# A change to a kernel

A Trainium2 kernel in Tile. Each change is traced through the code before it is run; then its result is given, and at the end why.

## The inputs

From the reference program:

~~~python
D_MODEL = 2048
BATCH = 1
SEQ = 128
DEPTH = 2
DEC_BATCH = 1
DEC_SEQ = 128
PAST_LEN = 128
GRID_W = 64
HEAD_DIM = 128
NA_HEADS = 4
GQA_Q_HEADS = 8
GQA_KV_HEADS = 2
GQA_GROUP = GQA_Q_HEADS // GQA_KV_HEADS
DIFF_HEADS = 4
DIFF_QK_DIM = HEAD_DIM // 2
NA_KH = 8
NA_KW = 16
NA_QC = NA_KW
NA_CB = 2 * NA_KW
Q_BLOCK = 128
D_FF = 4 * D_MODEL
ROPE_THETA = 10000.0
EPS = 1e-6
N_MOD = 6
NEG_BIG = -1e30
NA_W = NA_HEADS * HEAD_DIM
GQA_QW = GQA_Q_HEADS * HEAD_DIM
GQA_KVW = GQA_KV_HEADS * HEAD_DIM
DIFF_W = DIFF_HEADS * HEAD_DIM
D_IN = 3 * NA_W + GQA_QW + 2 * GQA_KVW + 3 * DIFF_W
D_MIX = NA_W + GQA_QW + DIFF_W
IN_SPLITS = (NA_W, 2 * NA_W, 3 * NA_W,
             3 * NA_W + GQA_QW,
             3 * NA_W + GQA_QW + GQA_KVW,
             3 * NA_W + GQA_QW + 2 * GQA_KVW,
             3 * NA_W + GQA_QW + 2 * GQA_KVW + DIFF_W,
             3 * NA_W + GQA_QW + 2 * GQA_KVW + 2 * DIFF_W)
kernel_name = "hybrid_diffusion_prefix_trunk_step"
~~~

The reference program's inputs, by name, type and shape:

~~~text
x_prompt: float32 [1, 128, 2048]
x_sample: float32 [1, 128, 2048]
c: float32 [1, 2048]
cache_na_k: float32 [1, 2, 128, 4, 128]
cache_na_v: float32 [1, 2, 128, 4, 128]
cache_gqa_k: float32 [1, 2, 128, 2, 128]
cache_gqa_v: float32 [1, 2, 128, 2, 128]
cache_diff_k: float32 [1, 2, 128, 4, 128]
cache_diff_v: float32 [1, 2, 128, 4, 128]
c_ctx: float32 [2048]
w_ada: float32 [2, 2048, 12288]
b_ada: float32 [2, 12288]
norm_g: float32 [2, 4, 2048]
w_in: float32 [2, 2048, 4608]
w_out: float32 [2, 2048, 2048]
na_rpb: float32 [2, 4, 15, 31]
gqa_q_g: float32 [2, 128]
gqa_k_g: float32 [2, 128]
diff_lam: float32 [2, 4, 64]
diff_g: float32 [2, 128]
w_up: float32 [2, 2048, 8192]
w_down: float32 [2, 8192, 2048]
~~~

## The kernel

This version passes the check below. Parts that the changes do not touch are left out, as marked.

~~~python
import math
from contextlib import ExitStack
import numpy as np
import concourse.bass as bass
import concourse.tile as tile
from concourse import mybir
from concourse._compat import with_exitstack
F32 = mybir.dt.float32
F32R = mybir.dt.float32r
AF = mybir.ActivationFunctionType
ALU = mybir.AluOpType
AX = mybir.AxisListType
PSUM = bass.MemoryType.PSUM
DRAM = bass.MemoryType.DRAM
L = 2
D = 2048
P = 128
# ... lines 18 to 33 stand in the diff
        for ab, pos in enumerate((t // 64, t % 64)):
            ang = (pos.astype(np.float32)[:, None] * inv[None, :]).astype(np.float32)
            cs, sn = np.cos(ang).astype(np.float32), np.sin(ang).astype(np.float32)
            o = 2 * half * ab
            c[:, co + o:co + o + half] = cs
            c[:, co + o + half:co + o + 2 * half] = cs
            c[:, so + o:so + o + half] = -sn
# ... lines 41 to 44 left out
    c[:, C_MK:C_MK + 64] = np.where((kc >= ws) & (kc < ws + 16), np.float32(0.0), np.float32(NEG))
    return c
@with_exitstack
def trunk(ctx: ExitStack, tc: tile.TileContext, I, O):
    nc = tc.nc
    pe, act, dve, pool = nc.tensor, nc.scalar, nc.vector, nc.gpsimd
    const = ctx.enter_context(tc.tile_pool(name="const", bufs=1))
    wp = ctx.enter_context(tc.tile_pool(name="wp", bufs=1))
    sp = ctx.enter_context(tc.tile_pool(name="sp", bufs=1))
    ps = ctx.enter_context(tc.tile_pool(name="ps", bufs=1, space=PSUM))
    dp = ctx.enter_context(tc.tile_pool(name="dp", bufs=1, space=DRAM))
# ... lines 56 to 65 stand in the diff
    hf = const.tile([P, 8], F32, name="hf")
    mods = [[const.tile([P, KT, 2], F32, name=f"mod{l}_{i}") for i in range(4)] for l in range(L)]
# ... lines 68 to 74 stand in the diff
        dve.tensor_scalar(out, ss, 1.0 / n, EPS, ALU.mult, ALU.add)
        pool.tensor_tensor(out, out, hf[:, 0:width], ALU.pow)
# ... lines 77 to 92 stand in the diff
    def ada_mm(l, sec, blk, kq, raw):
        if kq == 0:
            ada_live["ps"] = ps.tile([P, 512], F32, tag="ada", bufs=1, name="ada")
        pa = ada_live["ps"]
        for g in range(4):
            pe.matmul(pa[32 * g:32 * g + 32, :], sT[:, 4 * kq + g, :], raw[:, g * 512:(g + 1) * 512],
                      start=(kq == 0), stop=(kq == 3), tile_position=(0, 32 * g))
        if kq == 3:
            pt = sb([P, 512], "pt")
            act.activation(pt, pa, AF.Copy)
            fast.append(ada_post(l, sec, blk, pt))
    gcs = {}
    def ada_post(l, sec, blk, pt):
        if sec in (2, 5):
            w = 0 if sec == 2 else 1
# ... lines 108 to 124 stand in the diff
            for j in range(4):
                tr(m[:, j * P:(j + 1) * P], pt[:, j * P:(j + 1) * P])
            yield
            w = 0 if sec < 3 else 1
            is_sc = sec in (1, 4)
            dst = mods[l][2 * w + (0 if is_sc else 1)]
            red = st1[:, 0:8].rearrange("p (j v) -> p j v", v=2)
            dve.tensor_reduce(red, m.rearrange("p (j g c) -> p j c g", g=4, c=32)[:, :, 0:2, :], AX.X, ALU.add)
            k0 = 4 * blk
            for v in range(2):
                b = baT[:, l, 16 * sec + k0:16 * sec + k0 + 4]
                o = dst[:, k0:k0 + 4, v]
                if is_sc:
                    dve.scalar_tensor_tensor(o, red[:, :, v], 1.0, b, ALU.add, ALU.add)
                    dve.tensor_tensor(o, o, ngT[:, l, 2 * w, k0:k0 + 4], ALU.mult)
# ... lines 140 to 252 stand in the diff
            return tiles[k // 4][:, k % 4, p, s * P:(s + 1) * P]
        return f
    def rope(v, heads, d):
# ... lines 256 to 263 stand in the diff
        v5 = v.rearrange("p (h a i k) -> p h a i k", h=heads, a=2, i=2)
        u5 = u[:, 0:w].rearrange("p (h a i k) -> p h a i k", h=heads, a=2, i=2)
        sv = cs[:, so:so + d].rearrange("p (a i k) -> p a i k", a=2, i=2)
        for i in range(2):
            sbc = sv[:, :, i, :].unsqueeze(1).to_broadcast([P, heads, 2, hd])
            dve.tensor_tensor(u5[:, :, :, i, :], v5[:, :, :, 1 - i, :], sbc, ALU.mult)
        dve.tensor_tensor(v, t[:, 0:w], u[:, 0:w], ALU.add)
# ... lines 271 to 277 stand in the diff
        yield
        rstd(r[:, 0:2 * heads], r[:, 0:2 * heads], P, 2 * heads)
        yield
        for s in range(2):
            for h in range(heads):
                c = slice(h * P, (h + 1) * P)
                i = s * heads + h
                dve.scalar_tensor_tensor(v[:, s, c], v[:, s, c], r[:, i:i + 1], g, ALU.mult, ALU.mult)
    def transposed(dst, src, n, scale=None):
        m = psm()
        for j in range(n):
            tr(m[:, j * P:(j + 1) * P], src[:, j * P:(j + 1) * P])
        yield
        mv = m[:, 0:n * P].rearrange("p (j q) -> p j q", j=n)
# ... lines 292 to 298 stand in the diff
        hi = sub[:, :, 0, s * P:(s + 1) * P]
        act.activation(hi, mv, AF.Copy)
        dve.tensor_tensor(sub[:, :, 1, s * P:(s + 1) * P], mv, hi.bitcast(F32), ALU.subtract)
    def softmax_unit(s, qT, kT, vs, sub, bias):
        nch = 1 + s
        keys = P * nch
        wk = sb([P, 2, 4, 256], "big", 5)
        pr, pT = wk[:, 0], wk[:, 1].rearrange("p h k -> p (h k)").rearrange("p (c n) -> p c n", c=2)
        hb = 4 // nch
        nm, sm = st2(), st2()
# ... lines 309 to 316 left out
        for b in range(nch):
            mv = ms[b].rearrange("p (h k) -> p h k", k=keys)
            if bias and s == 1:
                dve.tensor_tensor(mv[:, :, 0:P], mv[:, :, 0:P], biasB[:, b * hb:(b + 1) * hb, :], ALU.add)
            dve.tensor_reduce(nm[:, b * hb:(b + 1) * hb], mv, AX.X, ALU.max, negate=True)
        yield
        for b in range(nch):
            for i in range(hb):
                h = b * hb + i
                act.activation(pr[:, h, 0:keys], ms[b][:, i * keys:(i + 1) * keys], AF.Exp, bias=nm[:, h:h + 1],
                               accum_out=sm[:, h:h + 1])
        yield
        dve.reciprocal(sm[:, 0:4], sm[:, 0:4])
        for h in range(4):
            dve.tensor_scalar(pr[:, h, 0:keys], pr[:, h, 0:keys], sm[:, h:h + 1], None, ALU.mult)
        yield
        ms = []
        for c in range(nch):
            m = psm()
            ms.append(m)
            for h in range(4):
                tr(m[:, h * P:(h + 1) * P], pr[:, h, c * P:(c + 1) * P])
        yield
        for c in range(nch):
            if c == 0:
                act.activation(pT[:, c], ms[c], AF.Copy)
# ... lines 343 to 346 left out
        if vs(0, None) is not None:
# ... lines 348 to 350 left out
            for h in range(4):
                for c in range(nch):
                    pe.matmul(m[:, h * P:(h + 1) * P], vs(c, h), pT[:, c, h * P:(h + 1) * P],
                              start=(c == 0), stop=(c == nch - 1))
        yield
        split_out(sub, s, m)
    def gqa(l, stq, stk, oT):
# ... lines 358 to 366 stand in the diff
        yield from transposed(kT[:, 0:2, :], stk[:, 0, 0, 0:256], 2)
        yield from transposed(kT[:, 4:8:2, :], stk[:, 1, 0, 0:256], 2)
        yield from transposed(kT[:, 5:9:2, :], ck[:, 0:256], 2)
        for n in range(2):
            yield from head_norm(stq[:, :, n, :], 4, qg)
            rope(stq[:, 1, n, :], 4, 128)
            yield
            qT = [sb([P, 4, P], "qT", 2) for _ in range(2)]
            for s in range(2):
                yield from transposed(qT[s], stq[:, s, n, :], 4, P ** -0.5)
            for s in range(2):
# ... lines 378 to 380 left out
                        return kT[:, n, :]
                    return kT[:, 4 + 2 * n:6 + 2 * n, :].rearrange("p c k -> p (c k)")
                def vf(c, h):
                    if c == 0:
                        return stk[:, s, 0, 256 + n * P:256 + (n + 1) * P]
                    return cv[:, n * P:(n + 1) * P]
                yield from softmax_unit(s, qT[s], kf, vf, oT[1 + n], False)
# ... lines 388 to 395 stand in the diff
        yield from transposed(kT[:, 0:4, :], st01[:, 0, 1, :], 4)
        yield from transposed(kv[:, :, 0, :], st01[:, 1, 1, :], 4)
        yield from transposed(kv[:, :, 1, :], ck, 4)
        qT = [sb([P, 4, P], "qT", 2) for _ in range(2)]
        for s in range(2):
            yield from transposed(qT[s], st01[:, s, 0, :], 4, P ** -0.5)
        for s in range(2):
# ... lines 403 to 407 left out
            def vf(c, h):
                if h is None:
                    return None
                if c == 0:
                    return st2_[:, s, 0, h * P:(h + 1) * P]
                return cv[:, h * P:(h + 1) * P]
            yield from softmax_unit(s, qT[s], kf, vf, oT[0], True)
    def diff(l, stq, stkv, oT):
# ... lines 416 to 423 stand in the diff
        kT = sb([P, 12, P], "kT")
        kv = kT[:, 4:12, :].rearrange("p (h c) k -> p h c k", c=2)
        yield from transposed(kT[:, 0:4, :], stkv[:, 0, 0, :], 4)
        yield from transposed(kv[:, :, 0, :], stkv[:, 1, 0, :], 4)
        yield from transposed(kv[:, :, 1, :], ck, 4)
        qT = [sb([P, 4, P], "qT", 2) for _ in range(2)]
        for s in range(2):
            yield from transposed(qT[s], stq[:, s, 1, :], 4, 64 ** -0.5)
        for s in range(2):
# ... lines 433 to 436 left out
            wk = sb([P, 2, 4, 256], "big", 5)
            pr = [wk[:, 0], wk[:, 1]]
            for b in range(nch):
                ms = [psm() for _ in range(2)]
                for i in range(hb):
                    h = b * hb + i
                    for mp in range(2):
                        r = slice(64 * mp, 64 * mp + 64)
# ... lines 445 to 448 left out
                nm, sm = st2(), st2()
                for mp in range(2):
                    mv = ms[mp].rearrange("p (h k) -> p h k", k=keys)
                    dve.tensor_reduce(nm[:, 4 * mp:4 * mp + hb], mv, AX.X, ALU.max, negate=True)
                yield
                for mp in range(2):
                    for i in range(hb):
                        act.activation(pr[mp][:, b * hb + i, 0:keys], ms[mp][:, i * keys:(i + 1) * keys], AF.Exp,
                                       bias=nm[:, 4 * mp + i:4 * mp + i + 1],
                                       accum_out=sm[:, 4 * mp + i:4 * mp + i + 1])
# ... lines 459 to 461 left out
                dve.tensor_scalar(sm[:, 4:4 + hb], sm[:, 4:4 + hb], lam, None, ALU.mult)
                for i in range(hb):
                    h = b * hb + i
                    dve.tensor_scalar(pr[1][:, h, 0:keys], pr[1][:, h, 0:keys], sm[:, 4 + i:5 + i], None, ALU.mult)
                    dve.scalar_tensor_tensor(pr[0][:, h, 0:keys], pr[0][:, h, 0:keys], sm[:, i:i + 1],
                                             pr[1][:, h, 0:keys], ALU.mult, ALU.subtract)
# ... lines 468 to 470 left out
            for c in range(nch):
                m = psm()
                ms.append(m)
                for h in range(4):
                    tr(m[:, h * P:(h + 1) * P], pr[0][:, h, c * P:(c + 1) * P])
            yield
            for c in range(nch):
                if c == 0:
                    act.activation(pT[:, c], ms[c], AF.Copy)
                else:
                    dve.tensor_copy(pT[:, c], ms[c])
            yield
            m = psm()
            for h in range(4):
                hc = slice(h * P, (h + 1) * P)
                for c in range(nch):
                    v = stkv[:, s, 1, hc] if c == 0 else cv[:, hc]
# ... lines 488 to 499 stand in the diff
            yield
            m = psm()
            for h in range(4):
                tr(m[:, h * P:(h + 1) * P], o[:, h * P:(h + 1) * P])
            yield
            split_out(oT[3], s, m)
# ... lines 506 to 515 stand in the diff
        r = st2()
        dve.tensor_reduce(r[:, 0:2], pv, AX.X, ALU.add)
# ... lines 518 to 532 stand in the diff
    fast, slow = [], []
    def step_list(lst, n):
        for _ in range(n):
            if not lst:
                return
            try:
                next(lst[0])
# ... lines 540 to 545 left out
    def call(fn):
        items.append(("call", fn))
    def ada_items(l, secblks):
        return [("ada", I["w_ada"][l, sec * 4 + blk, kq], (l, sec, blk, kq)) for sec, blk in secblks for kq in range(4)]
    def modblocks(w):
        return [(3 * w + i, f) for f in range(4) for i in range(2)]
    def gateblocks(w):
        return [(3 * w + 2, b) for b in range(4)]
    def weave(trunk_items, fill, tail=0):
        nf = len(fill) - tail
        nt = sum(1 for i in trunk_items if i[0] == "t")
        t = used = 0
        for it in trunk_items:
            items.append(it)
            if it[0] == "t":
                t += 1
                while used < nf and used * nt < t * nf:
                    items.append(fill[used])
                    used += 1
        items.extend(fill[used:])
    def tchunks(src, base, n, grp, kts_of, pre=None):
        out = []
        for c in range(n):
            kts = kts_of(c)
# ... lines 570 to 584 stand in the diff
            S["oT"] = [sb([P, 4, 2, 256], "big", 5, F32R) for _ in range(4)]
        def start_gqa(S=S, l=l):
            S["g_gqa"] = gqa(l, S["34"], S["56"], S["oT"])
            slow.append(S["g_gqa"])
        def start_diff(S=S, l=l):
            S["g_diff"] = diff(l, S["56"], S["78"], S["oT"])
            slow.append(S["g_diff"])
        def start_na(S=S, l=l):
            S["g_na"] = na(l, S["01"], S["2"], S["oT"])
            slow.append(S["g_na"])
        xl = lhs_of(XT)
        k2 = lambda c: [2 * c, 2 * c + 1]
# ... lines 597 to 641 stand in the diff
            rest += tchunks(I["w_out"][l], 8 * nh, 8, Group(2, KT, o_lhs(), wout_done(nh)), ko, need)
        weave(rest, fill, 3)
        def after_attn(S=S, l=l):
            drain_fast()
            new_xt()
            residual(S["rows"], ssA[0], False)
# ... lines 648 to 668 stand in the diff
                c = slice(nt * 512, (nt + 1) * 512)
                rw = M["rows"][s]
                if q == 0:
# ... lines 672 to 679 stand in the diff
            return f
        rest = []
# ... lines 682 to 694 stand in the diff
        call(after_mlp)
    def drain_fast():
        while fast:
            step_list(fast, 1)
    chunks = [it for it in items if it[0] != "call"]
    raws = {}
    state = {"dma": 0, "live": 0, "split": 0}
    subs = [(i, j) for i, it in enumerate(chunks) if it[0] == "t" for j in range(2)]
    sub_no = {}
    for k, v in enumerate(subs):
        sub_no[v] = k
    splits = {}
    def issue():
        while state["dma"] < len(chunks) and state["live"] < NRAW:
            i = state["dma"]
            r = wp.tile([P, 2048], F32, tag="raw", bufs=NRAW, name="raw")
# ... lines 711 to 714 left out
    def split_to(k):
        while state["split"] <= min(k, len(subs) - 1):
# ... lines 717 to 720 left out
            wh = wp.tile([P, 1024], F32R, tag="wh", bufs=NW, name="wh")
            wl = wp.tile([P, 1024], F32R, tag="wl", bufs=NW, name="wl")
            act.activation(wh, r, AF.Copy)
            dve.tensor_tensor(wl, r, wh.bitcast(F32), ALU.subtract)
            splits[(i, j)] = (wh, wl)
# ... lines 726 to 731 left out
    for it in items:
        if it[0] == "call":
            it[1]()
            continue
        issue()
        if it[0] == "ada":
            l, sec, blk, kq = it[2]
            r = raws.pop(ci)
            ada_mm(l, sec, blk, kq, r)
            state["live"] -= 1
            issue()
            step_list(fast, 1)
# ... lines 744 to 753 stand in the diff
    drain_fast()
def _f(a):
    return np.ascontiguousarray(a)
def _layout(v):
    g = {}
    g["consts"] = _consts()
    g["xp"] = _f(v["x_prompt"].reshape(P, D))
    g["xs"] = _f(v["x_sample"].reshape(P, D))
    g["cT"] = _f(np.stack([v["c_ctx"].reshape(KT, P).T, v["c"].reshape(KT, P).T], 1))
    ba, ng = v["b_ada"], v["norm_g"]
    g["baT"] = _f(ba.reshape(L, 96, P).transpose(2, 0, 1))
    g["ngT"] = _f(ng.reshape(L, 4, KT, P).transpose(3, 0, 1, 2))
# ... lines 766 to 772 stand in the diff
    g["qg"], g["kg"], g["dg"] = _f(v["gqa_q_g"]), _f(v["gqa_k_g"]), _f(v["diff_g"])
    g["lam"] = _f(v["diff_lam"].reshape(L, 256))
    g["rpb"] = _f(v["na_rpb"][:, :, 6:9, :].reshape(L, 12, 31))
    for a, b in (("c_na_k", "cache_na_k"), ("c_na_v", "cache_na_v"), ("c_gqa_k", "cache_gqa_k"),
                 ("c_gqa_v", "cache_gqa_v"), ("c_diff_k", "cache_diff_k"), ("c_diff_v", "cache_diff_v")):
        g[a] = _f(v[b].reshape(L, P, -1))
    def tiles(w, kt):
        l, k, n = w.shape
        return w.reshape(l, k // (P * kt), kt, P, n).transpose(0, 1, 3, 2, 4).reshape(l, k // (P * kt), P, kt * n)
    wa = v["w_ada"].reshape(L, 4, 4, P, 24, 512).transpose(0, 4, 1, 3, 2, 5)
    g["w_ada"] = _f(wa.reshape(L, 24, 4, P, 2048))
    wi = v["w_in"]
    g["w_in"] = _f(np.concatenate(
        [tiles(wi[:, :, o:o + 1024], 2) for o in (1536, 2560, 3584, 0)] + [tiles(wi[:, :, 1024:1536], 4)], 1))
    wo = np.concatenate([v["w_out"][:, 512:], v["w_out"][:, :512]], 1)
    g["w_out"] = _f(np.concatenate([tiles(wo[:, :, o:o + 1024], 2) for o in (0, 1024)], 1))
    g["w_up"] = _f(np.concatenate([tiles(v["w_up"][:, :, o:o + 512], 4) for o in range(0, 8192, 512)], 1))
    g["w_down"] = _f(np.concatenate(
        [tiles(v["w_down"][:, k:k + 2048, o:o + 1024], 2) for k in range(0, 8192, 2048) for o in (0, 1024)], 1))
    return g
# ... lines 793 to 800 stand in the diff
    nc = bacc.Bacc("TRN2", target_bir_lowering=False, num_devices=1)
    arrays = {k + "_in": a for k, a in _layout({k: np.asarray(a) for k, a in inputs.items()}).items()}
    I = {k[:-3]: nc.dram_tensor(k, a.shape, mybir.dt.from_np(a.dtype), kind="ExternalInput").ap()
         for k, a in arrays.items()}
    O = {k: nc.dram_tensor(k + "_out", s, F32, kind="ExternalOutput").ap() for k, s in _OUTS.items()}
    with tile.TileContext(nc) as tc:
        build(tc, I, O)
    r = run_bass_kernel_spmd(nc, [arrays], core_ids=[0]).results[0]
    o = {k: r[k + "_out"] for k in _OUTS}
    kv = [o[k].reshape(1, L, P, -1, 128) for k in ("nk", "nv", "gk", "gv", "dk", "dv")]
    return (o["yp"].reshape(1, P, D), o["ys"].reshape(1, P, D)) + tuple(kv)
~~~

## The check

Each version is built for the chip and then run in the instruction-level simulator with its race detector on. The run must end, and the outputs must be finite and agree with the reference within bounds. A version can fail by a data race, a semaphore race, a deadlock, NaN or inf, wrong values, a read of memory that it has not written, or a refusal by the build. The simulator fills memory that was never written with NaN and refuses most reads of bytes that still belong to an earlier tile. Tile gives a tile its slot at its first write; tiles of one tag take their slots in the order in which the code first writes them, while other ready work may be reordered; a deadlock over slots is found when the kernel is built.

## Change 1, to the kernel above

~~~diff
--- before.py
+++ after.py
@@ -18,16 +18,22 @@
 KT = D // P
 EPS = 1e-6
 NEG = -1e30
-NRAW = 3
+NRAW = 5
 NW = 3
-C_ID, C_SEL, C_SV, C_GC, C_GS, C_DC, C_DS, C_MK, C_END = 0, 128, 160, 416, 544, 672, 736, 800, 864
+NTMP = 3
+NB = 4
+NACC = 4
+N3, N2 = 8, 16
+C_ID, C_SEL, C_GC, C_GS, C_DC, C_DS, C_MK, C_LO, C_SV, C_END = 0, 128, 160, 288, 416, 480, 544, 608, 609, 865
 def _consts():
     c = np.zeros((P, C_END), np.float32)
     c[:, C_ID:C_ID + P] = np.eye(P, dtype=np.float32)
     for g in range(4):
         for v in range(2):
-            c[32 * g + v, C_SEL + v] = 1.0
-            c[32 * g + v, C_SV + P * v:C_SV + P * (v + 1)] = 1.0
+            c[32 * g + v, C_SEL + v] = c[32 * g + v, C_SEL + 2 + v] = 1.0
+            for r in (v, 2 + v):
+                c[32 * g + r, C_SV + P * v:C_SV + P * (v + 1)] = 1.0
+            c[32 * g + 2 + v, C_LO] = -1.0
     t = np.arange(P)
     for half, co, so in ((32, C_GC, C_GS), (16, C_DC, C_DS)):
         inv = (np.float32(10000.0) ** (-np.arange(half, dtype=np.float32) / np.float32(half))).astype(np.float32)
@@ -56,10 +62,12 @@
     def sb(shape, tag, bufs=1, dt=F32):
         return sp.tile(shape, dt, tag=tag, bufs=bufs, name=tag)
     def psm():
-        return ps.tile([P, 512], F32, tag="m", bufs=2, name="m")
-    cs = const.tile([P, C_END], F32, name="cs")
+        return ps.tile([P, 512], F32, tag="m", bufs=7 - NACC, name="m")
+    cs = const.tile([P, C_SV], F32, name="cs")
     ident = cs[:, C_ID:C_ID + P]
-    x = [const.tile([P, D], F32, name=f"x{s}") for s in range(2)]
+    sv = const.tile([P, 2 * P], F32R, name="sv")
+    x = [None, None]
+    xd = [I["xp"], I["xs"]]
     sT = const.tile([P, KT, 32], F32, name="sT")
     baT = const.tile([P, L, 96], F32, name="baT")
     ngT = const.tile([P, L, 4, KT], F32, name="ngT")
@@ -68,7 +76,6 @@
     biasB = const.tile([P, 4, P], F32, name="biasB")
     bcs = const.tile([P, 3, P], F32, name="bcs")
     lam = const.tile([P, 1], F32, name="lam")
-    rz = const.tile([12, 127], F32, name="rz")
     ssA = [const.tile([P, 2, 4], F32, name=f"ssA{i}") for i in range(2)]
     st1 = const.tile([P, 8], F32, name="st1")
     def rstd(out, ss, n, width):
@@ -77,16 +84,16 @@
     def tr(out, in_):
         pe.transpose(out, in_, ident)
     def startup():
-        nc.scalar.dma_start(cs, I["consts"])
         cT = sb([P, 2, KT], "cT")
         nc.scalar.dma_start(cT, I["cT"])
+        nc.scalar.dma_start(cs, I["consts"][:, 0:C_SV])
+        svf = sb([P, 512], "tmp", NTMP)
+        nc.scalar.dma_start(svf[:, 0:2 * P], I["consts"][:, C_SV:C_END])
         nc.scalar.dma_start(baT, I["baT"])
         nc.scalar.dma_start(ngT, I["ngT"])
-        for s in range(2):
-            nc.scalar.dma_start(x[s], I["xp" if s == 0 else "xs"])
+        act.activation(sv, svf[:, 0:2 * P], AF.Copy)
         dve.memset(sT, 0.0)
         dve.memset(hf, -0.5)
-        dve.memset(rz, 0.0)
         for v in range(2):
             act.activation(sT[:, :, v], cT[:, v, :], AF.Silu)
     ada_live = {}
@@ -108,17 +115,20 @@
             if blk == 0:
                 gb = sb([P, 512], "gb")
                 gg = sb([P, 512], "gg")
-                pool.dma_start(gb, I["gb"][l, w])
-                pool.dma_start(gg, I["gg"][l, w])
-                gcs[(l, w)] = (sb([P, 512], "gc"), gb, gg)
+                nc.sync.dma_start(gb, I["gb"][l, w])
+                nc.sync.dma_start(gg, I["gg"][l, w])
+                gcs[(l, w)] = (sb([P, 512], "gc", dt=F32R), gb, gg)
             gc, gb, gg = gcs[(l, w)]
             yield
             m = psm()
             r = slice(32 * blk, 32 * blk + 32)
             pe.matmul(m[r, :], cs[:, C_SEL:C_SEL + 32], pt, start=True, stop=True, tile_position=(0, 32 * blk))
             yield
-            dve.tensor_tensor(gc[r, :], m[r, :], gb[r, :], ALU.add)
-            dve.tensor_tensor(gc[r, :], gc[r, :], gg[r, :], ALU.mult)
+            t, h = sb([P, 512], "tmp", NTMP), sb([P, 512], "tmp", NTMP, F32R)
+            dve.tensor_tensor(t[r, :], m[r, :], gb[r, :], ALU.add)
+            dve.tensor_tensor(t[r, :], t[r, :], gg[r, :], ALU.mult)
+            act.activation(h[r, :], t[r, :], AF.Copy)
+            dve.scalar_tensor_tensor(gc[r, :], h[r, :].bitcast(F32), cs[r, C_LO:C_LO + 1], t[r, :], ALU.mult, ALU.add)
         else:
             yield
             m = psm()
@@ -140,113 +150,143 @@
                 else:
                     dve.tensor_tensor(o, red[:, :, v], b, ALU.add)
     XT = [None] * 4
-    xn = [None, None]
+    xr = [None, None]
+    nt = [None]
     def new_xt():
         for f in range(4):
             XT[f] = sb([P, 4, 2, 256], f"XT{f}", dt=F32R)
     def make_xt(l, w, f):
         scl, sh = mods[l][2 * w], mods[l][2 * w + 1]
-        for s in range(2):
+        c = slice(512 * f, 512 * f + 512)
+        for s in range(2):
+            r = xr[s][:, s:s + 1]
+            xn, t = nt[0][:, 2 * s], nt[0][:, 2 * s + 1]
+            if s == 0:
+                dve.tensor_scalar(xn, x[s][:, c], r, None, ALU.mult)
+            else:
+                act.activation(xn, x[s][:, c], AF.Copy, scale=r)
             m = psm()
             for j in range(4):
                 k = 4 * f + j
-                tr(m[:, j * P:(j + 1) * P], xn[s][:, k * P:(k + 1) * P])
-            t = sb([P, 512], "tmp", 2)
+                tr(m[:, j * P:(j + 1) * P], xn[:, j * P:(j + 1) * P])
+            step = 2 if f == 0 else 4
             for j in range(4):
                 k = 4 * f + j
-                dve.tensor_scalar(t[:, j * P:(j + 1) * P], m[:, j * P:(j + 1) * P],
-                                  scl[:, k, s:s + 1], sh[:, k, s:s + 1], ALU.mult, ALU.add)
-            tv = t.rearrange("p (j q) -> p j q", j=4)
-            hi = XT[f][:, :, 0, s * P:(s + 1) * P]
-            act.activation(hi, tv, AF.Copy)
-            dve.tensor_tensor(XT[f][:, :, 1, s * P:(s + 1) * P], tv, hi.bitcast(F32), ALU.subtract)
+                jc = slice(j * P, (j + 1) * P)
+                if s == 0:
+                    dve.tensor_scalar(t[:, jc], m[:, jc], scl[:, k, s:s + 1], sh[:, k, s:s + 1], ALU.mult, ALU.add)
+                else:
+                    act.activation(t[:, jc], m[:, jc], AF.Identity, bias=sh[:, k, s:s + 1], scale=scl[:, k, s:s + 1])
+                if (j + 1) % step == 0:
+                    j0 = j + 1 - step
+                    tv = t[:, j0 * P:(j + 1) * P].rearrange("p (j q) -> p j q", j=step)
+                    hi = XT[f][:, j0:j + 1, 0, s * P:(s + 1) * P]
+                    act.activation(hi, tv, AF.Copy)
+                    dve.tensor_tensor(XT[f][:, j0:j + 1, 1, s * P:(s + 1) * P], tv, hi.bitcast(F32), ALU.subtract)
     def pre_norm_first():
-        r = st2()
-        for s in range(2):
-            xn[s] = sb([P, D], "stg", 4)
-            act.activation(xn[s], x[s], AF.Square, accum_out=r[:, s:s + 1])
-        rstd(r[:, 0:2], r[:, 0:2], D, 2)
-        for s in range(2):
+        nt[0] = sb([P, 4, 512], "big", 5)
+        for s in range(2):
+            x[s] = sb([P, D], "big", 5)
+            nc.sync.dma_start(x[s], xd[s])
+        for s in range(2):
+            r = st2()
+            ss2 = st2()
             for n in range(4):
-                c = slice(n * 512, (n + 1) * 512)
-                dve.tensor_scalar(xn[s][:, c], x[s][:, c], r[:, s:s + 1], None, ALU.mult)
+                j = sb([P, 512], "tmp", NTMP)
+                act.activation(j, x[s][:, 512 * n:512 * n + 512], AF.Square, accum_out=ss2[:, n:n + 1])
+            dve.tensor_reduce(r[:, s:s + 1], ss2[:, 0:4], AX.X, ALU.add)
+            rstd(r[:, s:s + 1], r[:, s:s + 1], D, 1)
+            xr[s] = r
     def st2():
-        return sb([P, 8], "st2", 4)
+        return sb([P, 8], "st2", 8)
     def gate_bc(l, w, s, n):
         m = psm()
         gc = gcs[(l, w)][0]
         r = slice(32 * n, 32 * n + 32)
-        pe.matmul(m, cs[r, C_SV + P * s:C_SV + P * (s + 1)], gc[r, :], start=True, stop=True,
+        pe.matmul(m, sv[r, P * s:P * (s + 1)], gc[r, :], start=True, stop=True,
                   tile_position=(32 * n, 0))
         return m
+    def store_x():
+        for s in range(2):
+            xd[s] = dp.tile([P, D], F32, tag="xd", bufs=4, name="xd")
+            nc.sync.dma_start(xd[s], x[s])
+    def load_x():
+        for s in range(2):
+            x[s] = sb([P, D], "stg", 4)
+            nc.sync.dma_start(x[s], xd[s])
     def residual(rows, ss, last):
-        r = st2()
-        dve.tensor_reduce(r[:, 0:2], ss, AX.X, ALU.add)
-        rstd(r[:, 0:2], r[:, 0:2], D, 2)
-        ss2 = st2()
-        for n in range(4):
-            for s in range(2):
+        if not last:
+            nt[0] = sb([P, 4, 512], "big", 5)
+        for s in range(2):
+            r = st2()
+            dve.tensor_reduce(r[:, 0:1], ss[:, s, :], AX.X, ALU.add)
+            rstd(r[:, 0:1], r[:, 0:1], D, 1)
+            ss2 = st2()
+            for n in range(4):
                 c = slice(n * 512, (n + 1) * 512)
-                dve.scalar_tensor_tensor(x[s][:, c], rows[s][:, c], r[:, s:s + 1], x[s][:, c], ALU.mult, ALU.add)
+                dve.scalar_tensor_tensor(x[s][:, c], rows[s][:, c], r[:, 0:1], x[s][:, c], ALU.mult, ALU.add)
                 if last:
                     nc.sync.dma_start(O["yp" if s == 0 else "ys"][:, c], x[s][:, c])
                 else:
-                    act.activation(rows[s][:, c], x[s][:, c], AF.Square, accum_out=ss2[:, 4 * s + n:4 * s + n + 1])
-        if last:
-            return
-        r2 = st2()
-        dve.tensor_reduce(r2[:, 0:2], ss2.rearrange("p (s n) -> p s n", s=2), AX.X, ALU.add)
-        rstd(r2[:, 0:2], r2[:, 0:2], D, 2)
-        for n in range(4):
-            for s in range(2):
-                c = slice(n * 512, (n + 1) * 512)
-                dve.tensor_scalar(rows[s][:, c], x[s][:, c], r2[:, s:s + 1], None, ALU.mult)
-        xn[0], xn[1] = rows
+                    act.activation(rows[s][:, c], x[s][:, c], AF.Square, accum_out=ss2[:, n:n + 1])
+            if not last:
+                xr[s] = st2()
+                dve.tensor_reduce(xr[s][:, s:s + 1], ss2[:, 0:4], AX.X, ALU.add)
+                rstd(xr[s][:, s:s + 1], xr[s][:, s:s + 1], D, 1)
     class Group:
-        def __init__(self, ntile, nk, lhs, done):
+        def __init__(self, ntile, nk, lhs, done, seg=None):
             self.n, self.nk, self.lhs, self.done = ntile, nk, lhs, done
+            self.seg = nk if seg is None else seg
             self.acc = None
             self.cnt = 0
-        def sub(self, kts, wh, wl):
-            cols = 512 * self.n
+        def run(self, steps):
             if self.acc is None:
-                self.acc = [[ps.tile([P, 512], F32, tag="acc", bufs=5, name="acc") for _ in range(self.n)]
+                self.acc = [[ps.tile([P, 512], F32, tag="acc", bufs=NACC, name="acc") for _ in range(self.n)]
                             for _ in range(2)]
-            for j, kt in enumerate(kts):
-                first, last = self.cnt == 0, self.cnt == self.nk - 1
-                for s in range(2):
-                    xh, xl = self.lhs(kt, s, 0), self.lhs(kt, s, 1)
-                    for n in range(self.n):
-                        c = slice(j * cols + n * 512, j * cols + (n + 1) * 512)
-                        a = self.acc[s][n]
+            q, i0 = divmod(self.cnt, self.seg)
+            end = i0 + len(steps) == self.seg
+            for s in range(2):
+                for n in range(self.n):
+                    a = self.acc[s][n]
+                    for i, (kt, wh, wl) in enumerate(steps):
+                        first, last = i0 + i == 0, i0 + i == self.seg - 1
+                        c = slice(n * 512, (n + 1) * 512)
+                        xh, xl = self.lhs(kt, s, 0), self.lhs(kt, s, 1)
                         pe.matmul(a, xh, wh[:, c], start=first, stop=False)
                         pe.matmul(a, xh, wl[:, c], start=False, stop=False)
                         pe.matmul(a, xl, wh[:, c], start=False, stop=last)
-                        if last:
-                            self.done(s, n, a)
-                self.cnt += 1
+                    if end:
+                        self.done(s, n, a, q)
+            self.cnt += len(steps)
+            if end:
+                self.acc = None
+        def left(self):
+            return self.seg - self.cnt % self.seg
     class UpGroup:
         def __init__(self, done):
             self.done = done
             self.acc = None
             self.cnt = 0
-        def sub(self, kts, wh, wl):
+        n = 1
+        def run(self, steps):
             if self.acc is None:
-                self.acc = [ps.tile([P, 512], F32, tag="acc", bufs=5, name="acc") for _ in range(4)]
-            for j, kt in enumerate(kts):
-                first, last = self.cnt == 0, self.cnt == KT - 1
-                xf = XT[kt // 4][:, kt % 4].rearrange("p h t -> p (h t)")
-                for f in range(4):
-                    c = slice(j * 512 + f * P, j * 512 + (f + 1) * P)
-                    a = self.acc[f]
-                    if first:
-                        pe.matmul(a, wh[:, c], xf, start=True, stop=False)
-                    pe.matmul(a[:, 0:256], wl[:, c], xf[:, 0:256], start=False, stop=False)
-                    if not first:
-                        pe.matmul(a, wh[:, c], xf, start=False, stop=last)
-                    if last:
-                        self.done(f, a)
-                self.cnt += 1
+                self.acc = [ps.tile([P, 512], F32, tag="acc", bufs=NACC, name="acc") for _ in range(2)]
+            end = self.cnt + len(steps) == KT
+            for f in range(4):
+                a = self.acc[f // 2][:, f % 2 * 256:f % 2 * 256 + 256]
+                c = slice(f * P, (f + 1) * P)
+                for i, (kt, wh, wl) in enumerate(steps):
+                    first = f % 2 == 0 and self.cnt + i == 0
+                    last = f % 2 == 1 and self.cnt + i == KT - 1
+                    xh, xl = XT[kt // 4][:, kt % 4, 0, :], XT[kt // 4][:, kt % 4, 1, :]
+                    pe.matmul(a, wh[:, c], xh, start=first, stop=False)
+                    pe.matmul(a, wh[:, c], xl, start=False, stop=False)
+                    pe.matmul(a, wl[:, c], xh, start=False, stop=last)
+                if end and f % 2:
+                    self.done(f // 2, self.acc[f // 2])
+            self.cnt += len(steps)
+        def left(self):
+            return KT - self.cnt
     def lhs_of(tiles, base=0):
         def f(kt, s, p):
             k = kt - base
@@ -256,8 +296,8 @@
         hd = d // 4
         co, so = (C_GC, C_GS) if d == 128 else (C_DC, C_DS)
         w = heads * d
-        t = sb([P, 512], "tmp", 2)
-        u = sb([P, 512], "tmp", 2)
+        t = sb([P, 512], "tmp", NTMP)
+        u = sb([P, 512], "tmp", NTMP)
         cb = cs[:, co:co + d].unsqueeze(1).to_broadcast([P, heads, d])
         dve.tensor_tensor(t[:, 0:w].rearrange("p (h d) -> p h d", h=heads), v.rearrange("p (h d) -> p h d", h=heads),
                           cb, ALU.mult)
@@ -271,7 +311,7 @@
     def head_norm(v, heads, g):
         r = st2()
         for s in range(2):
-            j = sb([P, 512], "tmp", 2)
+            j = sb([P, 512], "tmp", NTMP)
             act.activation(j[:, 0:heads * P], v[:, s, :], AF.Square)
             dve.tensor_reduce(r[:, s * heads:(s + 1) * heads], j[:, 0:heads * P].rearrange("p (h d) -> p h d", h=heads),
                               AX.X, ALU.add)
@@ -292,7 +332,7 @@
         act.activation(dst, mv, AF.Copy, scale=1.0 if scale is None else scale)
     def load_cache(nm, l, w):
         t = sb([P, 512], "ck" if nm.endswith("k") else "cv")
-        pool.dma_start(t[:, 0:w], I[nm][l])
+        nc.sync.dma_start(t[:, 0:w], I[nm][l])
         return t
     def split_out(sub, s, m):
         mv = m.rearrange("p (j q) -> p j q", j=4)
@@ -358,9 +398,9 @@
         qg, kg = bcs[:, 0, :], bcs[:, 1, :]
         ck = load_cache("c_gqa_k", l, 256)
         cv = load_cache("c_gqa_v", l, 256)
-        pool.dma_start(O["gv"][l], stk[:, 0, 0, 256:512])
+        nc.sync.dma_start(O["gv"][l], stk[:, 0, 0, 256:512])
         yield from head_norm(stk[:, :, 0, 0:256], 2, kg)
-        pool.dma_start(O["gk"][l], stk[:, 0, 0, 0:256])
+        nc.sync.dma_start(O["gk"][l], stk[:, 0, 0, 0:256])
         rope(stk[:, 1, 0, 0:256], 2, 128)
         yield
         kT = sb([P, 12, P], "kT")
@@ -388,8 +428,8 @@
     def na(l, st01, st2_, oT):
         ck = load_cache("c_na_k", l, 512)
         cv = load_cache("c_na_v", l, 512)
-        pool.dma_start(O["nk"][l], st01[:, 0, 1, :])
-        pool.dma_start(O["nv"][l], st2_[:, 0, 0, :])
+        nc.sync.dma_start(O["nk"][l], st01[:, 0, 1, :])
+        nc.sync.dma_start(O["nv"][l], st2_[:, 0, 0, :])
         kT = sb([P, 12, P], "kT")
         kv = kT[:, 4:12, :].rearrange("p (h c) k -> p h c k", c=2)
         yield
@@ -416,8 +456,8 @@
         ck = load_cache("c_diff_k", l, 512)
         cv = load_cache("c_diff_v", l, 512)
         dg = bcs[:, 2, :]
-        pool.dma_start(O["dk"][l], stkv[:, 0, 0, :])
-        pool.dma_start(O["dv"][l], stkv[:, 0, 1, :])
+        nc.sync.dma_start(O["dk"][l], stkv[:, 0, 0, :])
+        nc.sync.dma_start(O["dv"][l], stkv[:, 0, 1, :])
         rope(stkv[:, 1, 0, :], 8, 64)
         yield
         rope(stq[:, 1, 1, :], 8, 64)
@@ -488,12 +528,12 @@
                     pe.matmul(m[:, hc], pT[:, c, hc], v, start=(c == 0), stop=(c == nch - 1))
             yield
             r = st2()
-            o = sb([P, 512], "tmp", 2)
+            o = sb([P, 512], "tmp", NTMP)
             act.activation(o, m, AF.Square)
             dve.tensor_reduce(r[:, 0:4], o.rearrange("p (h d) -> p h d", h=4), AX.X, ALU.add)
             rstd(r[:, 0:4], r[:, 0:4], P, 4)
             yield
-            o = sb([P, 512], "tmp", 2)
+            o = sb([P, 512], "tmp", NTMP)
             for h in range(4):
                 hc = slice(h * P, (h + 1) * P)
                 dve.scalar_tensor_tensor(o[:, hc], m[:, hc], r[:, h:h + 1], dg, ALU.mult, ALU.mult)
@@ -506,10 +546,11 @@
     def layer_consts(l):
         li = 0.8 - 0.6 * math.exp(-0.3 * l)
         for i, nm in enumerate(("qg", "kg", "dg")):
-            pool.dma_start(bcs[:, i, :], I[nm][l:l + 1, :].to_broadcast([P, P]))
+            nc.sync.dma_start(bcs[:, i, :], I[nm][l:l + 1, :].to_broadcast([P, P]))
         dve.tensor_scalar(bcs[:, 2, :], bcs[:, 2, :], 1.0 - li, None, ALU.mult)
-        lf = sb([P, 512], "tmp", 2)
-        pool.dma_start(lf[:, 0:256], I["lam"][l:l + 1, :].to_broadcast([P, 256]))
+        tg = ("big", 5) if l == 0 else ("stg", 4)
+        lf = sb([P, 512], *tg)
+        nc.sync.dma_start(lf[:, 0:256], I["lam"][l:l + 1, :].to_broadcast([P, 256]))
         lv = lf[:, 0:256].rearrange("p (a b d) -> p a b d", a=2, b=2)
         pv = lf[:, 256:384].rearrange("p (a d) -> p a d", a=2)
         dve.tensor_tensor(pv, lv[:, :, 0, :], lv[:, :, 1, :], ALU.mult)
@@ -518,15 +559,17 @@
         act.activation(r[:, 0:2], r[:, 0:2], AF.Exp)
         dve.tensor_tensor(lam, r[:, 0:1], r[:, 1:2], ALU.subtract)
         dve.tensor_scalar(lam, lam, li, None, ALU.add)
-        pool.dma_start(rz[:, 48:79], I["rpb"][l])
+        rz = lf[0:12, 384:511]
+        dve.memset(rz, 0.0)
+        nc.sync.dma_start(rz[:, 48:79], I["rpb"][l])
         sc = dp.tile([12, 64, 127], F32, tag="rpbz", bufs=1, name="rpbz")
-        pool.dma_start(sc, rz.unsqueeze(1).to_broadcast([12, 64, 127]))
+        nc.sync.dma_start(sc, rz.unsqueeze(1).to_broadcast([12, 64, 127]))
         for rq in range(2):
             for rk in range(2):
                 row = rk - rq + 1
                 b0 = sc[row:row + 1, 0, 63:127]
                 src = bass.AP(tensor=b0.tensor, offset=b0.offset, ap=[[126, 64], [3 * 64 * 127, 4], [1, 64]])
-                pool.dma_start(biasB[rq * 64:(rq + 1) * 64, :, rk * 64:(rk + 1) * 64], src)
+                nc.sync.dma_start(biasB[rq * 64:(rq + 1) * 64, :, rk * 64:(rk + 1) * 64], src)
         bv = biasB.rearrange("p h (r c) -> p (h r) c", r=2)
         dve.tensor_tensor(bv, bv, cs[:, C_MK:C_MK + 64].unsqueeze(1).to_broadcast([P, 8, 64]), ALU.add)
     items = []
@@ -570,15 +613,18 @@
             h = len(kts) // 2
             out.append(("t", src[base + c], grp, (kts[:h], kts[h:]), pre if pre is None else pre(kts)))
         return out
-    fill_next = []
     for l in range(L):
         S = {}
-        def stg_done(key, ntile, after=None, S=S):
-            def f(s, n, a):
+        def stg_done(key, ntile, after=None, S=S, nseg=4 if l == 0 else 1):
+            def f(s, n, a, q):
                 if key not in S:
                     S[key] = sb([P, 2, ntile, 512], "stg", 4)
-                act.activation(S[key][:, s, n, :], a, AF.Copy)
-                if s == 1 and n == ntile - 1 and after is not None:
+                o = S[key][:, s, n, :]
+                if q == 0:
+                    act.activation(o, a, AF.Copy)
+                else:
+                    dve.tensor_tensor(o, o, a, ALU.add)
+                if s == 1 and n == ntile - 1 and q == nseg - 1 and after is not None:
                     after()
             return f
         def begin(S=S):
@@ -597,45 +643,57 @@
         k4 = lambda c: [4 * c + i for i in range(4)]
         wi = I["w_in"][l]
         call(new_xt)
-        call(lambda l=l: layer_consts(l))
         call(begin)
-        gA = Group(2, KT, xl, stg_done("34", 2))
-        cA = tchunks(wi, 0, 8, gA, k2)
+        after = {"34": None, "56": start_gqa, "78": start_diff, "01": None}
+        gr = [Group(2, KT, xl, stg_done(key, 2, after[key]), 4 if l == 0 else None) for key in after]
+        cG = [tchunks(wi, 8 * i, 8, g, k2) for i, g in enumerate(gr)]
+        g2 = Group(1, KT, xl, stg_done("2", 1, start_na, nseg=1))
+        c2 = tchunks(wi, 32, 4, g2, k4)
+        fill = ada_items(l, gateblocks(0) + modblocks(1) if l == 0 else
+                         modblocks(1)[:1] + gateblocks(0) + modblocks(1)[1:])
         if l == 0:
             items.insert(0, ("call", startup))
+            a0 = ada_items(l, [(0, 0), (1, 0)])
+            items.extend(a0[:3])
             call(pre_norm_first)
+            items.extend(a0[3:])
             for f in range(4):
-                items.extend(ada_items(l, [(0, f), (1, f)]))
                 call(lambda f=f: (drain_fast(), make_xt(0, 0, f)))
-                items.extend(cA[2 * f:2 * f + 2])
-            rest = []
-            fill = ada_items(l, gateblocks(0) + modblocks(1))
+                ch = [c for cg in cG for c in cg[2 * f:2 * f + 2]]
+                if f == 1:
+                    call(lambda l=l: layer_consts(l))
+                if f < 3:
+                    weave(ch, ada_items(l, [(0, f + 1), (1, f + 1)]))
+                else:
+                    weave(ch, fill[:N3])
+            weave(c2, fill[N3:N2])
+            rest, fill = [], fill[N2:]
         else:
             for f in range(4):
                 call(lambda f=f: make_xt(1, 0, f))
-                items.extend(fill_next[f * len(fill_next) // 4:(f + 1) * len(fill_next) // 4])
-            rest = list(cA)
-            fill = ada_items(l, gateblocks(0) + modblocks(1))
-        rest += tchunks(wi, 8, 8, Group(2, KT, xl, stg_done("56", 2, start_gqa)), k2)
-        rest += tchunks(wi, 16, 8, Group(2, KT, xl, stg_done("78", 2, start_diff)), k2)
-        rest += tchunks(wi, 24, 8, Group(2, KT, xl, stg_done("01", 2)), k2)
-        rest += tchunks(wi, 32, 4, Group(1, KT, xl, stg_done("2", 1, start_na)), k4)
+            items.extend(fill[:NB])
+            fill = fill[NB:]
+            cG[0].insert(3, ("call", store_x))
+            rest = [c for cg in cG for c in cg] + c2
         def o_lhs(S=S):
             return lambda kt, s, p: S["oT"][kt // 4][:, kt % 4, p, s * P:(s + 1) * P]
         def need(kts, S=S):
             g = "g_na" if kts[0] < 4 else ("g_gqa" if kts[0] < 12 else "g_diff")
             return lambda: drain(S[g])
         def wout_done(nh, S=S, l=l):
-            def f(s, n, a):
+            def f(s, n, a, _):
+                drain_fast()
                 if "rows" not in S:
                     S["rows"] = [sb([P, D], "stg", 4) for _ in range(2)]
                 nt = 2 * nh + n
                 c = slice(nt * 512, (nt + 1) * 512)
-                j = sb([P, 512], "tmp", 2)
+                j = sb([P, 512], "tmp", NTMP)
                 act.activation(j, a, AF.Square, accum_out=ssA[0][:, s, nt:nt + 1])
                 m = gate_bc(l, 0, s, nt)
                 act.activation(S["rows"][s][:, c], a, AF.Copy)
                 dve.tensor_tensor(S["rows"][s][:, c], S["rows"][s][:, c], m, ALU.mult)
+                if (nt, s) == (1, 1):
+                    load_x()
             return f
         ko = lambda c: [(2 * c + 4) % KT, (2 * c + 5) % KT]
         for nh in range(2):
@@ -648,21 +706,25 @@
         call(after_attn)
         for f in range(4):
             call(lambda f=f, l=l: make_xt(l, 1, f))
+        fill = ada_items(l, gateblocks(1))
+        items.extend(fill[:NB])
+        fill = fill[NB:]
         M = {"a": [None] * 16}
         def up_done(g, M=M):
             def f(i, a):
                 if i == 0:
                     M["a"][g] = sb([P, 4, 2, 256], "big", 5, F32R)
                 A = M["a"][g]
-                t = sb([P, 512], "tmp", 2)
-                dve.tensor_copy(t[:, 0:256], a[:, 0:256])
-                dve.tensor_tensor(t[:, 0:256], t[:, 0:256], a[:, 256:512], ALU.add)
-                dve.scalar_tensor_tensor(t[:, 256:512], t[:, 0:256], 0.0, t[:, 0:256], ALU.max, ALU.mult)
-                act.activation(A[:, i, 0, :], t[:, 256:512], AF.Copy)
-                dve.tensor_tensor(A[:, i, 1, :], t[:, 256:512], A[:, i, 0, :].bitcast(F32), ALU.subtract)
+                t = sb([P, 512], "tmp", NTMP)
+                act.activation(t, a, AF.Relu)
+                act.activation(t, t, AF.Square)
+                hi = A[:, 2 * i:2 * i + 2, 0, :]
+                tv = t.rearrange("p (f q) -> p f q", f=2)
+                act.activation(hi, tv, AF.Copy)
+                dve.tensor_tensor(A[:, 2 * i:2 * i + 2, 1, :], tv, hi.bitcast(F32), ALU.subtract)
             return f
         def down_done(q, nh, M=M, l=l):
-            def f(s, n, a):
+            def f(s, n, a, _):
                 if "rows" not in M:
                     M["rows"] = [sb([P, D], "stg", 4) for _ in range(2)]
                 nt = 2 * nh + n
@@ -672,8 +734,11 @@
                     act.activation(rw[:, c], a, AF.Copy)
                 else:
                     dve.tensor_tensor(rw[:, c], rw[:, c], a, ALU.add)
+                if (q, nt, s) == (3, 1, 1):
+                    load_x()
                 if q == 3:
-                    j = sb([P, 512], "tmp", 2)
+                    drain_fast()
+                    j = sb([P, 512], "tmp", NTMP)
                     act.activation(j, rw[:, c], AF.Square, accum_out=ssA[1][:, s, nt:nt + 1])
                     m = gate_bc(l, 1, s, nt)
                     dve.tensor_tensor(rw[:, c], rw[:, c], m, ALU.mult)
@@ -682,13 +747,18 @@
         for q in range(4):
             for g in range(4):
                 rest += tchunks(I["w_up"][l], 4 * (4 * q + g), 4, UpGroup(up_done(4 * q + g)), k4)
+                if q == g == 0:
+                    rest.insert(3, ("call", store_x))
             for nh in range(2):
                 al = lambda kt, s, p, M=M, q=q: M["a"][4 * q + kt // 4][:, kt % 4, p, s * P:(s + 1) * P]
                 rest += tchunks(I["w_down"][l], 16 * q + 8 * nh, 8, Group(2, KT, al, down_done(q, nh)), k2)
-        fill = ada_items(l, gateblocks(1))
         if l + 1 < L:
             fill += ada_items(l + 1, modblocks(0))
-        weave(rest, fill, 0)
+        weave(rest[:64], fill[:len(fill) // 2], 0)
+        if l + 1 < L:
+            call(lambda l=l: layer_consts(l + 1))
+        weave(rest[64:112], fill[len(fill) // 2:], 0)
+        items.extend(rest[112:])
         def after_mlp(M=M, l=l):
             drain_fast()
             residual(M["rows"], ssA[1], l == L - 1)
@@ -744,10 +814,19 @@
         else:
             if it[4] is not None:
                 it[4]()
+            g, ksub = it[2], it[3]
+            w = 512 * g.n
+            whole = g.left() == 2 * len(ksub[0])
+            steps = []
             for j in range(2):
                 split_to(sub_no[(ci, j)] + NW - 1)
                 wh, wl = splits.pop((ci, j))
-                it[2].sub(it[3][j], wh, wl)
+                steps += [(kt, wh[:, i * w:(i + 1) * w], wl[:, i * w:(i + 1) * w]) for i, kt in enumerate(ksub[j])]
+                if not whole:
+                    g.run(steps)
+                    steps = []
+                elif j == 1:
+                    g.run(steps)
                 step_list(fast, 1)
                 step_list(slow, 2)
         ci += 1
@@ -766,7 +845,7 @@
     gb = np.zeros((L, 2, 4, 32, 512), np.float32)
     gg = np.zeros((L, 2, 4, 32, 512), np.float32)
     for w in range(2):
-        for r in range(2):
+        for r in range(4):
             gb[:, w, :, r] = ba.reshape(L, 6, 4, 512)[:, 2 + 3 * w]
             gg[:, w, :, r] = ng.reshape(L, 4, 4, 512)[:, 1 + 2 * w]
     g["gb"], g["gg"] = gb.reshape(L, 2, P, 512), gg.reshape(L, 2, P, 512)
@@ -793,8 +872,7 @@
 _OUTS = {"yp": (P, D), "ys": (P, D), "nk": (L, P, 512), "nv": (L, P, 512), "gk": (L, P, 256), "gv": (L, P, 256),
          "dk": (L, P, 512), "dv": (L, P, 512)}
 def build(tc, I, O):
-    if True:
-        trunk(tc, I, O)
+    trunk(tc, I, O)
 def kernel(**inputs):
     import concourse.bacc as bacc
     from concourse.bass_utils import run_bass_kernel_spmd
~~~

### Trace

1. The diff in order, without judgement.
 - Constants: `NRAW` 5, `NTMP` 3, `NACC` 4; the `consts` columns are re-laid and `C_LO` is new.
 - Pools: `m` gets `7 - NACC` buffers; `cs` shrinks to `C_SV` columns; `sv` is F32R; `x` leaves `const`; `rz` goes.
 - `startup`: DMA order, `svf` in `tmp`.
 - `ada_post`: `gc` is F32R and holds hi/lo rows.
 - `make_xt`, `pre_norm_first`, `residual`: `nt` and `x` in `big` or `stg`, `xr` in `st2`; `store_x` and `load_x` go through DRAM tag `xd`.
 - `Group` gains segments and `run`; `UpGroup` uses two banks.
 - `pool.dma_start` becomes `nc.sync.dma_start`; `layer_consts` takes `lf` from `big` or `stg`.
 - Layer 0 interleaves four groups; `up_done`, the fills, the main loop and the `gb`/`gg` rows change.

2. Constants. 0, 128, 160, 288, 416, 480, 544, 608, 609, 865 have widths 128, 32, 128, 128, 64, 64, 64, 1, 256, which match every use. `svf[:, 0:2 * P]` takes columns 609 to 864, 256 wide. Closed.

3. Gate rows. The selector has columns v and 2+v, so m rows 32·blk+v and 32·blk+2+v both hold the gate. `gb` and `gg` are filled for r in 0..3. `gc` = h·`C_LO` + t: rows 0 and 1 have coefficient 0 and give t rounded to F32R; rows 2 and 3 have -1 and give t - h. Rows 4 to 31 have zero selector and zero `gb`, hence 0. `sv` has ones at rows v and 2+v, so the matmul sums hi and lo. Both operands are written as F32R. Operand rows and tile row 32n agree. Closed.

4. PSUM space: `m` 3 + `acc` 4 + `ada` 1 = 8 banks, the chip's count. A two-wide group needs 4 `acc`, `UpGroup` needs 2. Can four interleaved groups in layer 0 exceed 4? For one f, each group gets chunks 2f and 2f+1, 4 k-tiles = `seg`. At the first chunk `left()` is 4 against 2, so two single-step runs; at the second it is 2, so one run with i0 = 2 and `end` true, after which `self.acc = None`. One group is open at a time.

5. Segment sums. `q` = 0 copies into `S[key]`, q = 1..3 add from PSUM on the Vector engine. `after` fires at q = 3 in layer 0, at q = 0 in layer 1, where seg is 16. `g2` has seg 16 and `nseg=1`. The first k-tile of each segment starts anew. Closed.

6. `UpGroup` shares a bank between two column halves. Does f = 1 accumulate on stale data? The first matmul of f = 0 has start and, as the Trainium skill's PSUM page says, clears the bits over the whole 2 KiB bank; f = 1 then finds bits clear in columns 256..511 and overwrites, later adds. f = 0 is not started again (`self.cnt + i == 0` only). That page also says last_mm has no effect on hardware, so there the half without a stop is harmless. Both halves wait on the same `wh` and XT, and f = 0 comes first in code. `done(0)` runs after f = 1; `A[:, 2*i:2*i+2, 0, :]` is [P, 2, 256] and matches `tv`. Relu then Square is the old max·t. Closed.

7. Split buffers. With NW = 3 and `whole`, at j = 0 subs k..k+2 are split; at j = 1 `split_to` reaches k+3 before the matmuls of k are written. Is this a cycle? The write of k+3 waits for the release of k, that is, for the matmuls of k. Those need subs k and k+1 and an `acc` slot freed by earlier evacuations; nothing in them needs k+3. No cycle, even were ACT held in code order.

8. `big`, 5 slots. Start: x0, x1, nt, lf = 4. `oT` from `begin` gets slots only when attention writes them, after `make_xt` f = 3 has finished with x and nt. Then four oT and one wk = 5. After attention nt takes one once oT is read; A tiles take 4. Closed.

9. `stg`, 4 slots. 34, 56, 78, 01, then "2" waits for gqa to leave 34; gqa does not need "2". By the first `wout_done` the `need` calls have drained gqa, diff and na. rows ×2, then `load_x` ×2 = 4. In the MLP x is stored at list index 3 and freed before the down rows; lf of layer 1 makes 3, and x is loaded at (3,1,1). In layer 1 `store_x` stands after 3 chunks, before "34" is written at chunk 8.

10. x through DRAM. Layer 0 attention loads from `xd = [I["xp"], I["xs"]]`; no change to x came before. Each residual's x is stored before the next load, and `xd[s]` is then the new tile. Tile orders DRAM tile write and read by their semaphores. `rz` is memset, then partly overwritten by DMA, then read, all in `lf`, whose columns 384..510 miss 0..383.

11. Gates ready? Layer 0: 16 gate items lie in `fill[:N2]`, before w_out. Layer 1: after 4 mod items, 16 gate items among 41 woven over 52 chunks finish near chunk 21, before w_out. `drain_fast()` in the done functions finishes the posts; these run from `run`, not inside a generator. `gc` has one slot; its next writer follows all earlier `gate_bc` in code. MLP gate: 4 items before, 12 within. The tail of 3 is emitted before `after_attn`, which drains.

12. SBUF bytes per partition. const: 2436+1024+2048+768+512+32+1024+2048+1536+4+64+32 = 11528. wp: 40960+24576 = 65536. sp: cT 128, tmp 6144, pt 2048, gb/gg/gc 6144, XT 32768, big 40960, stg 32768, ck/cv 4096, kT 6144, qT 4096, st2 256 = 135552. Sum 212616. The SBUF page gives 224 - 16, about 208 KiB (at most 212992), so at most 376 bytes remain. Rounding to 32 bytes adds 56. Coarser rounding could exceed it; the printed lines do not settle the granularity.

13. Operands. `AF.Copy` with `scale=r` as a [P, 1] operand and `AF.Identity` with pointer bias and scale: the ScalarE page allows scale and bias as per-partition pointers. Plain DMAs from the sync queue do not cast (F32 both sides). `xr[s][:, s:s + 1]` is written in `pre_norm_first` and `residual` under the same column. `x[s][:, c]`, xn and t of [P, 512] match; hi slices of step 2 or 4 are rewritten whole.

14. Weighing. No fault was met. The riskiest points are the room of at most 376 bytes, and the shared `UpGroup` bank, which closes on `first = f % 2 == 0 and self.cnt + i == 0`. The forecast is a pass, with a build refusal over space as the likeliest alternative.

Verdict before the run: it passes the check (chance of passing: 77 in 100).

### Result

The version passed the check.

## Why change 1 passed

A near version read memory that it had not written, or went out of bounds:

~~~text
RuntimeError: Attempt to read data for sbuf tensor gc_12713 (id: 1638) accessed memory that's potentially conflicting with
  - gc_3682 (line 63, id: 532)
~~~

From that version to this one:

~~~diff
--- before.py
+++ after.py
@@ -650,5 +650,6 @@
         g2 = Group(1, KT, xl, stg_done("2", 1, start_na, nseg=1))
         c2 = tchunks(wi, 32, 4, g2, k4)
-        fill = ada_items(l, gateblocks(0) + modblocks(1) if l == 0 else modblocks(1) + gateblocks(0))
+        fill = ada_items(l, gateblocks(0) + modblocks(1) if l == 0 else
+                         modblocks(1)[:1] + gateblocks(0) + modblocks(1)[1:])
         if l == 0:
             items.insert(0, ("call", startup))
@@ -682,4 +683,5 @@
         def wout_done(nh, S=S, l=l):
             def f(s, n, a, _):
+                drain_fast()
                 if "rows" not in S:
                     S["rows"] = [sb([P, D], "stg", 4) for _ in range(2)]
@@ -736,4 +738,5 @@
                     load_x()
                 if q == 3:
+                    drain_fast()
                     j = sb([P, 512], "tmp", NTMP)
                     act.activation(j, rw[:, c], AF.Square, accum_out=ssA[1][:, s, nt:nt + 1])
@@ -755,5 +758,6 @@
         if l + 1 < L:
             call(lambda l=l: layer_consts(l + 1))
-        weave(rest[64:], fill[len(fill) // 2:], 0)
+        weave(rest[64:112], fill[len(fill) // 2:], 0)
+        items.extend(rest[112:])
         def after_mlp(M=M, l=l):
             drain_fast()
~~~

The place that could most easily break is `gc`: one slot, filled in four 32-row writes by `ada_post`, and read 32 rows at a time in `gate_bc`. Every row must be written, in code order, before its read.

In layer 1 the passing order is one mod block, then the gates. `fill[:NB]` takes the mod block, so 16 gate items lead the woven 41. The last is emitted after chunk 20 of 52; `w_out` starts at chunk 37. `drain_fast()` in `wout_done` then finishes any pending post.

The near version had `modblocks(1) + gateblocks(0)`. After `fill[:NB]`, gate blocks end at fill indices 31, 35, 39 and 43. When chunk 44 finishes the first `w_out` half, 34 items have been emitted (indices 0 to 33). Block 1 is incomplete, so rows 32 to 63 of the new tile are unwritten when `gate_bc` reads them; indices 41 to 43 came only after the last chunk. Those bytes still belonged to the earlier `gc`, as the message says: `gc_12713` against `gc_3682`. The message does not name the layer or rows; layer 1 attention is likely, by count. The rule (most reads of bytes that still belong to an earlier tile are refused) comes from the check and its message. None of the four hunks was run alone.

On a chip. No chip run of this version is shown, and a pass in the simulator leaves that open.

The trace in hindsight. Step 11 decided it: it asked "Gates ready?" and placed the layer 1 gates before w_out, with `drain_fast()` finishing the posts. Its "finish near chunk 21" is, counted exactly, chunk 20, since 15·52 = 780 is below 20·41 = 820 but not below 19·41 = 779. Step 14 then listed the 376 bytes and the shared `UpGroup` bank as the riskiest points and left the gate order out. The pass settles step 12's open doubt about rounding: the build found room. The sums of step 12 recount to 212616.

To carry over. When background work that fills a single-slot tile piece by piece is woven among consumer chunks, count at which chunk each piece is emitted and compare it with the first chunk that reads that piece, including any items held back as a tail.
